# A change to a kernel

A Trainium2 kernel in Tile. Each change is traced through the code before it is run; then its result is given, and at the end why.

## The inputs

From the reference program:

~~~python
D_MODEL = 1024
BATCH = 1
SEQ = 512
DEPTH = 2
D_MIX = D_MODEL
CHUNK = 128
A_GROUPS = 4
A_WIDTH = D_MIX // 4
A_HEAD = A_WIDTH // A_GROUPS
B_GROUPS = 4
B_WIDTH = D_MIX // 4
CONV_W = 3
C_HEADS = 4
C_WIDTH = D_MIX // 2
C_HEAD = C_WIDTH // C_HEADS
ROPE_BASE = 10000.0
D_PROJ = 2 * A_WIDTH + 3 * B_WIDTH + 4 * C_WIDTH
D_FF = 2816
MACARON = 0.5
EPS = 1e-6
N_EVEN = (DEPTH + 1) // 2
N_ODD = DEPTH // 2
POOL_DIM = D_MODEL // 2
POOL_WINDOWS = (2, 4, 8, 16)
N_POOL_GROUPS = len(POOL_WINDOWS)
POOL_GROUP_DIM = POOL_DIM // N_POOL_GROUPS
MLA_HEADS = 8
QK_NOPE_DIM = 64
QK_ROPE_DIM = 32
QK_DIM = QK_NOPE_DIM + QK_ROPE_DIM
V_HEAD_DIM = 64
Q_LORA_RANK = 256
KV_LORA_RANK = 128
Q_BLOCK = 128
EVEN_IN_DIM = POOL_DIM + Q_LORA_RANK + KV_LORA_RANK + QK_ROPE_DIM
EVEN_MIX_DIM = POOL_DIM + MLA_HEADS * V_HEAD_DIM
LRU_WIDTH = D_MODEL
LRU_HEADS = 4
LRU_HEAD_DIM = LRU_WIDTH // LRU_HEADS
CONV_WIDTH = 4
LRU_C = 8.0
MEM_TOKENS = 256
MEM_HEADS = 4
RMS_EPS = 1e-6
def setup_inputs(seed=0):
    out = dict(first_inputs(seed))
    for name, value in second_inputs(seed + 1).items():
        if name != "x":
            out[name + "_2"] = value
    return out
def setup_inputs(seed=0):
    import zlib
    import numpy as np
    out = dict(_drawn_inputs(seed))
    spreads = {}
    factors = {'ev_norm_2': 4.138,
     'ev_pool_scale_2': 4.693,
     'ev_q_norm_2': 8.0,
     'ev_kv_norm_2': 8.0,
     'od_norm_2': 4.72,
     'od_b_rgate_2': 8.0,
     'od_b_igate_2': 8.0,
     'xa_norm_x_2': 8.0,
     'xa_norm_mem_2': 8.0,
     'ffn_norm_2': 3.138,
     'final_norm_2': 2.792}
    for name, (base, spread) in spreads.items():
        noise = np.random.default_rng([zlib.crc32(name.encode()), seed]).standard_normal(out[name].shape)
        drawn = base * np.exp(spread * noise) if base else spread * noise
        out[name] = __import__('jax').numpy.asarray(drawn.astype(out[name].dtype))
    for name, factor in factors.items():
        out[name] = (out[name] * factor).astype(out[name].dtype)
    return out
~~~

## The kernel

This version passes the check below. Parts that the changes do not touch are left out, as marked.

~~~python
import math
from contextlib import ExitStack
import numpy as np
import concourse.bass as bass
import concourse.tile as tile
from concourse import mybir
from concourse._compat import with_exitstack
F32 = mybir.dt.float32
F32R = mybir.dt.float32r
BF16 = mybir.dt.bfloat16
I32 = mybir.dt.int32
AF = mybir.ActivationFunctionType
ALU = mybir.AluOpType
AX = mybir.AxisListType
P = 128
S = 512
D = 1024
KC = D // P
NF = 22
PARTS = (range(0, 8), range(8, 15), range(15, 22))
M = 256
EPS = 1e-6
WINDOWS = (2, 4, 8, 16)
PAD = 16
_COLS = {}
_NCOL = 0
def _add_col(name, n):
    global _NCOL
    _COLS[name] = _NCOL
    _NCOL += n
for _l in range(2):
    for _n in ("ffn1", "mix", "ffn2"):
        _add_col(f"{_n}{_l}", 8)
    _add_col(f"vn{_l}", 2)
    _add_col(f"conv{_l}", 6)
    _add_col(f"gn{_l}", 4)
    _add_col(f"xax{_l}", 8)
    _add_col(f"xam{_l}", 8)
    _add_col(f"ffn{_l}", 8)
for _n, _k in (
    ("final", 8), ("ev", 8), ("ps", 4), ("qn", 2), ("kvn", 1), ("od", 8), ("oconv", 32),
    ("ocb", 8), ("obr", 8), ("obi", 8), ("lam", 8), ("final2", 8),
):
    _add_col(_n, _k)
@with_exitstack
def kernel_body(ctx: ExitStack, tc: tile.TileContext, A, out):
    nc = tc.nc
    V, SC, T, G = nc.vector, nc.scalar, nc.tensor, nc.gpsimd
    MUL, ADD, SUB, MAX, MIN = ALU.mult, ALU.add, ALU.subtract, ALU.max, ALU.min
    cp = ctx.enter_context(tc.tile_pool(name="cp", bufs=1))
    wp = ctx.enter_context(tc.tile_pool(name="wp", bufs=1))
    pp = ctx.enter_context(tc.tile_pool(name="pp", bufs=1))
    sp = ctx.enter_context(tc.tile_pool(name="sp", bufs=2))
    ps_p = ctx.enter_context(tc.tile_pool(name="ps_p", bufs=8, space=bass.MemoryType.PSUM))
    uid = [0]
    lab = ['i']
    def nm(s):
        uid[0] += 1
        return f"{s}_{lab[0]}_{uid[0]}"
    def page(tag, dt=F32, n=S):
        return pp.tile([P, n], dt, tag=tag, name=nm(tag))
    def scr(i, n=S):
        return sp.tile([P, n], F32, tag=f"s{i}", name=nm(f"s{i}"))
    def small(tag, n, bufs=2):
        return sp.tile([P, n], F32, tag=tag, name=nm(tag), bufs=bufs)
    def psum(n=S):
        return ps_p.tile([P, n], F32, tag="ps", name=nm("ps"))
    def const(name, n, dt=F32):
        t = cp.tile([P, n], dt, tag=name, name=name)
        nc.sync.dma_start(t, A[name])
        return t
    x = [cp.tile([P, S], F32, tag=f"x{k}", name=f"x{k}") for k in range(KC)]
    nc.sync.dma_start(x[0], A["x"][:, 0, :])
    cols = const("cols", _NCOL)
    ones = cp.tile([P, P], F32, tag="ones", name="ones")
    G.memset(ones, 1.0)
    late = {}
    def col(name, i=0):
        j = _COLS[name] + i
        return cols[:, j:j + 1]
    def load_late():
        for n, k in (("c_ident", P), ("c_rope", 3), ("c_corr", 4 * PAD)):
            late[n] = const(n, k)
        neg = scr(0, P)
        nc.sync.dma_start(neg, A["c_neg"])
        for n, src in (("ident16", late["c_ident"]), ("neg16", neg)):
            late[n] = cp.tile([P, P], BF16, tag=n, name=n)
            V.tensor_copy(late[n], src)
    def tt(o, a, b, op):
        V.tensor_tensor(o, a, b, op=op)
    def weight(src, n):
        raw = wp.tile([P, 1024], F32, tag="wr", name=nm("wr"), bufs=3)
        nc.sync.dma_start(raw[:, :n], src)
        hi = wp.tile([P, 1024], F32R, tag="wh", name=nm("wh"), bufs=5)
        lo = wp.tile([P, 1024], F32R, tag="wl", name=nm("wl"), bufs=5)
        SC.activation(hi[:, :n], raw[:, :n], AF.Copy)
        tt(lo[:, :n], raw[:, :n], hi[:, :n].bitcast(F32), SUB)
        return hi, lo
    def split(hi, lo, src):
        SC.activation(hi, src, AF.Copy)
        tt(lo, src, hi.bitcast(F32), SUB)
    def split_scaled(hi, lo, src, g):
        SC.activation(hi, src, AF.Identity, scale=g)
        V.scalar_tensor_tensor(lo, src, g, hi.bitcast(F32), op0=MUL, op1=SUB)
    def mm3(ps, a, b, start, stop):
        T.matmul(ps, lhsT=a[0], rhs=b[0], start=start, stop=False)
        T.matmul(ps, lhsT=a[0], rhs=b[1], start=False, stop=False)
        T.matmul(ps, lhsT=a[1], rhs=b[0], start=False, stop=stop)
    def mm(ps, a, b, start=True, stop=True):
        T.matmul(ps, lhsT=a, rhs=b, start=start, stop=stop)
    def chunk(w, k, n=P, base=0):
        return w[0][:, base + k * n:base + (k + 1) * n], w[1][:, base + k * n:base + (k + 1) * n]
    early = []
    def project(srcs, rhs, kcs, n=S):
        ws = [early.pop(0) if early else weight(s, len(kcs) * P) for s in srcs]
        pss = [psum(n) for _ in srcs]
        for i, k in enumerate(kcs):
            for w, ps in zip(ws, pss):
                mm3(ps, chunk(w, k), rhs[k], i == 0, i == len(kcs) - 1)
        return pss
    def project_rows(src2, lhs, toks):
        pss = [psum(256) for _ in toks]
        for half in range(2):
            w = weight(src2[half], 1024)
            for t, ps in zip(toks, pss):
                for k4 in range(4):
                    k = half * 4 + k4
                    a = (lhs[k][0][:, t * P:(t + 1) * P], lhs[k][1][:, t * P:(t + 1) * P])
                    mm3(ps, a, chunk(w, k4, 256), k == 0, k == KC - 1)
        return pss
    def project_steps(src, rhs, kcs, step, done):
        w, ps = weight(src, len(kcs) * P), psum()
        for i, k in enumerate(kcs):
            mm3(ps, chunk(w, k), rhs[k], i == 0, i == len(kcs) - 1)
            if i == len(kcs) - 1:
                done(ps)
            elif i % step == step - 1:
                yield
    class Pipe:
        def __init__(self):
            self.live = []
        def round(self, unit=None):
            self.live = [u for u in self.live if next(u, self) is not self]
            if unit is not None and next(unit, self) is not self:
                self.live.append(unit)
        def flush(self):
            while self.live:
                self.round()
    def rsqrt_of(o, v, t0, t1, y0):
        SC.activation(y0, v, AF.Abs_reciprocal_sqrt)
        V.scalar_tensor_tensor(t0, v, -0.5, y0, op0=MUL, op1=MUL)
        tt(t1, t0, y0, MUL)
        V.scalar_tensor_tensor(o, t1, 1.5, y0, op0=ADD, op1=MUL)
    class Norm:
        def __init__(self, dim, n=S):
            self.dim, self.n, self.acc = dim, n, None
        def add(self, src):
            if self.acc is None:
                self.acc = sp.tile([P, self.n], F32, tag="acc", name=nm("acc"), bufs=1)
                SC.activation(self.acc, src, AF.Square)
            else:
                sq = scr(0, self.n)
                SC.activation(sq, src, AF.Square)
                if self.pool:
                    G.tensor_tensor(self.acc, sq, self.acc, op=ADD)
                else:
                    tt(self.acc, self.acc, sq, ADD)
        done = None
        pool = False
        def get(self):
            if self.done is None:
                self.done = self.finish()
            return self.done
        def finish(self, o=None):
            n = self.n
            ps = psum(n)
            mm(ps, ones, self.acc)
            v, y0, t0, t1 = scr(0, n), scr(1, n), scr(2, n), scr(3, n)
            V.tensor_scalar(v, ps, 1.0 / self.dim, EPS, op0=MUL, op1=ADD)
            if o is None:
                o = sp.tile([P, S], F32, tag="rstd", name=nm("rstd"), bufs=2)[:, :n]
            rsqrt_of(o, v, t0, t1, y0)
            return o
    def to_cols(r, n, tag="rcol"):
        ps = psum(n)
        for j in range(n):
            mm(ps[:, j:j + 1], r[:, j * P:(j + 1) * P], late["c_ident"][:, 0:1])
        o = small(tag, n)
        V.tensor_copy(o, ps)
        return o
    def xg_tile(k, part, dt=F32R, n=S):
        return pp.tile([P, n], dt, tag=f"X{k}{part}", name=nm("xg"))
    def a_tile(k):
        return (pp.tile([P, S], F32R, tag=f"A{k}h", name=nm("ah")),
                pp.tile([P, S], F32R, tag=f"A{k}l", name=nm("al")))
    class State:
        xg = None
        norm = None
    st = State()
    def norm_chunk(k, gname, pool=False):
        if k == 0:
            st.norm = Norm(D)
            st.norm.pool = pool
            st.xg = [None] * KC
        if gname is not None:
            st.xg[k] = (xg_tile(k, "h"), xg_tile(k, "l"))
            split_scaled(st.xg[k][0], st.xg[k][1], x[k], col(gname, k))
        st.norm.add(x[k])
    def x_update(m, ps, coef, gname):
        V.scalar_tensor_tensor(x[m], ps, coef, x[m], op0=MUL, op1=ADD)
        norm_chunk(m, gname)
    def pair_steps(srcs, ys, kcs):
        ws, pss = [weight(s, KC * P) for s in srcs], [psum() for _ in srcs]
        for i, k in enumerate(kcs):
            for w, ps in zip(ws, pss):
                mm3(ps, chunk(w, k), ys[k], i == 0, i == len(kcs) - 1)
            yield pss
    def project_out(src, ys, kcs, gname, first=None, hook=None):
        lab[0] = lab[0] + "O"
        first = first or pair_steps(src[:2], ys, kcs)
        for pss in first:
            pass
        for m, ps in enumerate(pss):
            x_update(m, ps, 1.0, gname)
        for m in range(2, KC):
            if m == KC - 1 and hook is not None:
                hook()
            ps, = project([src[m]], ys, kcs)
            x_update(m, ps, 1.0, gname)
        return st.norm
    def final_norm(gname, r, k):
        V.scalar_tensor_tensor(x[k], x[k], col(gname, k), r.get(), op0=MUL, op1=MUL)
    def phase(n):
        lab[0] = n
    def ffn(rstd, w_gate, w_up, w_down, coef, gname, hook=None):
        base = lab[0]
        for pi, part in enumerate(PARTS):
            lab[0] = base + f"gu{pi}"
            if pi == 1 and hook is not None:
                hook()
            ys = []
            for i, f in enumerate(part):
                pg, pu = project([w_gate[f], w_up[f]], st.xg, range(KC))
                r = rstd.get()
                gs, sl, us, a = scr(0), scr(1), scr(2), scr(3)
                tt(gs, pg, r, MUL)
                SC.activation(sl, gs, AF.Silu)
                tt(us, pu, r, MUL)
                tt(a, us, sl, MUL)
                y = a_tile(i)
                split(y[0], y[1], a)
                ys.append(y)
            n = len(part)
            lab[0] = base + f"dn{pi}"
            for m in range(KC):
                ps, = project([w_down[m][:, part[0] * P:(part[-1] + 1) * P]], ys, range(n))
                if pi < len(PARTS) - 1:
                    V.scalar_tensor_tensor(x[m], ps, coef, x[m], op0=MUL, op1=ADD)
                else:
                    x_update(m, ps, coef, gname)
        return st.norm
    def first_mixer(l, rstd):
        w = A["w_in"][l]
        wv = A["w_in_v"][l]
        ys = [None] * KC
        vtok = [page(f"P{12 + j}") for j in range(4)]
        pss = project_rows(wv[1], st.xg, range(4))
        rstd = rstd.get()
        first_qk = project([w[10], w[14]], st.xg, range(KC))
        rcol = to_cols(rstd, 4)
        crs, srs = page("P0"), page("P1")
        for name, t in (("c_cos", crs), ("c_sin", srs)):
            c = scr(0)
            nc.sync.dma_start(c, A[name])
            tt(t, c, rstd, MUL)
        def values(half, pss):
            for j in range(4):
                SC.activation(vtok[j][:, half * 256:(half + 1) * 256], pss[j], AF.Identity,
                              scale=rcol[:, j:j + 1])
        values(0, pss)
        def rotated(ps, tag):
            a, b, o = scr(0), scr(1), page(tag)
            tt(a, ps, crs, MUL)
            tt(b[0:64], ps[64:128], srs[64:128], MUL)
            tt(b[64:128], ps[0:64], srs[0:64], MUL)
            tt(o, a, b, ADD)
            return o
        def retention(h):
            e = h % 2
            dec = page(f"P{16 + e}")
            nc.sync.dma_start(dec, A["c_dec"][h])
            pq, pk = first_qk if h == 0 else project([w[10 + h], w[14 + h]], st.xg, range(KC))
            qT = rotated(pq, f"P{2 + 2 * e}")
            kT = rotated(pk, f"P{3 + 2 * e}")
            pg, = project([w[22 + h]], st.xg, range(KC))
            gs, sg = scr(0), page(f"P{6 + e}")
            tt(gs, pg, rstd, MUL)
            SC.activation(sg, gs, AF.Silu)
            yield
            b0, b1 = page("B0", n=1024), page("B1", n=1024)
            sc = [b0[:, 0:512], b0[:, 512:896], b1[:, 0:256], b1[:, 512:640]]
            for j in range(4):
                n = S - j * P
                ps = psum(n)
                mm(ps, kT[:, j * P:(j + 1) * P], qT[:, j * P:])
                tt(sc[j], ps, dec[:, :n], MUL)
# ... lines 307 to 329 left out
        def gate_values():
# ... lines 331 to 347 left out
            wsr = pp.tile([P, S], F32, tag="A0h", name=nm("wsr"))
            ws, bb = (sp.tile([P, S], F32, tag="zq", name=nm("ws"), bufs=2) for _ in range(2))
# ... lines 350 to 404 left out
        pipe = Pipe()
# ... lines 406 to 412 left out
    def padded(tag):
        z = sp.tile([P, PAD + S], F32, tag=tag, name=nm(tag), bufs=2)
        G.memset(z[:, :PAD], 0.0)
        return z
    def inv_std(mv, n):
        v, y0, t0, t1, o = (small(f"iv{i}", 16) for i in range(5))
        V.tensor_scalar(v[:, :n], mv[:, 1:2 * n:2], EPS, None, op0=ADD)
        rsqrt_of(o[:, :n], v[:, :n], t0[:, :n], t1[:, :n], y0[:, :n])
        return o
    def mem_prep(l):
        raws, mg = [], []
        for i in range(2):
            t = page(f"B{i}", n=1024)
            nc.sync.dma_start(t.rearrange("p (k m) -> p k m", k=4), A["mem"][:, 4 * i:4 * i + 4, :])
            raws.append(t)
        acc = page("P15")
        for k in range(KC):
            raw = raws[k // 4][:, (k % 4) * M:(k % 4 + 1) * M]
            hl = page(f"P{k}", F32R)
            pair = (hl[:, 0:M], hl[:, M:2 * M])
            split_scaled(pair[0], pair[1], raw, col(f"xam{l}", k))
            mg.append(pair)
            if k % 2:
                two = raws[k // 4][:, (k % 4 - 1) * M:(k % 4 + 1) * M]
                if k == 1:
                    SC.activation(acc, two, AF.Square)
                else:
                    sq = page("P14")
                    SC.activation(sq, two, AF.Square)
                    tt(acc, acc, sq, ADD)
        ps = psum(M)
        mm(ps, ones, acc[:, :M], True, False)
        mm(ps, ones, acc[:, M:], False, True)
        a, b = page("P12"), page("P13")
        v, y0, t0, t1 = a[:, :M], a[:, M:], b[:, :M], b[:, M:]
        V.tensor_scalar(v, ps, 1.0 / D, EPS, op0=MUL, op1=ADD)
        r = page("B0", n=1024)[:, :M]
        rsqrt_of(r, v, t0, t1, y0)
        return mg, r
    def mem_kv(l, mg, r):
        rcol = to_cols(r, 2, "mcol")
        kk = [page(f"P{12 + i}") for i in range(4)]
        K = [kk[c // 2][:, (c % 2) * M:(c % 2 + 1) * M] for c in range(KC)]
        vv = [[page(f"P{16 + 2 * i + j}") for j in range(2)] for i in range(2)]
        kv[l] = (K, vv)
        for c in range(KC):
            ps, = project([A["xa_k"][l][c]], mg, range(KC), M)
            tt(K[c], ps, r, MUL)
            yield
        for q in range(4):
            pss = project_rows(A["xa_v"][l][q], mg, range(2))
            for i in range(2):
                SC.activation(vv[i][q // 2][:, (q % 2) * 256:(q % 2 + 1) * 256], pss[i], AF.Identity,
                              scale=rcol[:, i:i + 1])
            yield
    kv = {}
    def softmax_rows(ps, e):
        nb, sm, rc = (small(t, 1, 4) for t in ("nb", "sm", "rc"))
        V.reduce_max(out=nb, in_=ps, axis=AX.X, negate=True)
        SC.activation(e, ps, AF.Exp, bias=nb, accum_out=sm)
        V.reciprocal(rc, sm)
        V.tensor_scalar(e, e, rc, None, op0=MUL)
    def cross(l, rstd, gname):
        K, vv = kv[l]
        q, ys = {}, [None] * KC
        def query(c):
            def done(ps):
                q[c] = page(f"P{c}")
                V.scalar_tensor_tensor(q[c], ps, 1.0 / 16.0, rstd.get(), op0=MUL, op1=MUL)
            yield from project_steps(A["xa_q"][l][c], st.xg, range(KC), 4, done)
        def queries():
            for c in range(KC):
                yield from query(c)
                yield
        def unit(h, t, pT):
            ps = psum(M)
            for d in range(2):
                mm(ps, q[2 * h + d][:, t * P:(t + 1) * P], K[2 * h + d], d == 0, d == 1)
            e = scr(t % 2, M)
            softmax_rows(ps, e)
            yield
            yield
            pt = psum(M)
            for m in range(2):
                T.transpose(pt[:, m * P:(m + 1) * P], e[:, m * P:(m + 1) * P], late["c_ident"])
            SC.activation(
                pT.rearrange("p (m q) -> p m q", m=2)[:, :, t * P:(t + 1) * P],
                pt.rearrange("p (m q) -> p m q", m=2), AF.Copy)
            if t == 3:
                yield
                for d in range(2):
                    c = 2 * h + d
                    po = psum()
                    for m in range(2):
                        mm(po, vv[m][c // 4][:, (c % 4) * P:(c % 4 + 1) * P], pT[:, m * S:(m + 1) * S],
                           m == 0, m == 1)
                    ys[c] = a_tile(c)
                    split(ys[c][0], ys[c][1], po)
        qs = queries()
        for _ in range(5):
            next(qs, None)
        pipe = Pipe()
        for h in range(4):
            pT = page(f"B{h % 2}", n=1024)
            for t in range(4):
                pipe.round(unit(h, t, pT))
                next(qs, None)
        first = pair_steps(A["xa_o"][l][:2], ys, range(KC))
        for _ in range(3):
            next(first)
            next(first)
            pipe.round()
        return project_out(A["xa_o"][l], ys, range(KC), gname, first)
    def rotary_table():
        pos, ang, k0, k1 = scr(0), scr(1), scr(2), scr(3)
        posi = sp.tile([P, S], I32, tag="zq", name=nm("posi"), bufs=2)
        nc.sync.dma_start(posi, A["pos"])
        V.tensor_copy(pos, posi)
        V.tensor_scalar(ang, pos, late["c_rope"][:, 0:1], None, op0=MUL)
        V.tensor_scalar(k0, ang, 1.0 / (2.0 * math.pi), late["c_rope"][:, 1:2], op0=MUL, op1=ADD)
        big = 1.5 * 2.0 ** 23
        V.tensor_scalar(k1, k0, big, big, op0=ADD, op1=SUB)
        rem = 2.0 * math.pi
        for bits in (7, 7, 7, None):
            c = rem if bits is None else math.floor(rem * 2.0 ** (bits - 1 - math.floor(math.log2(rem)))) \
                / 2.0 ** (bits - 1 - math.floor(math.log2(rem)))
            rem -= c
            V.scalar_tensor_tensor(ang, k1, -c, ang, op0=MUL, op1=ADD)
        V.tensor_scalar(ang, ang, late["c_rope"][:, 2:3], 3.1415925, op0=ADD, op1=MIN)
        V.tensor_scalar(ang, ang, -3.1415925, None, op0=MAX)
        tab = sp.tile([P, PAD + S], F32, tag="zp", name=nm("tab"), bufs=2)[:, :S]
        SC.activation(tab, ang, AF.Sin)
        return tab
    def even_mixer(rstd, tab, gname):
        w = A["ev_w_in"]
        pcq = project([w[4], w[5]], st.xg, range(KC))
        rstd = rstd.get()
        nq = Norm(256)
        cq = []
        for c in range(2):
            t = scr(1)
            tt(t, pcq[c], rstd, MUL)
            pair = (page(f"P{5 + 2 * c}", F32R), page("P6" if c == 0 else "P0", F32R))
            split_scaled(pair[0], pair[1], t, col("qn", c))
            nq.add(t)
            cq.append(pair)
        pkv, pkr0 = project([w[6], w[7]], st.xg, range(KC))
        t = scr(1)
        tt(t, pkv, rstd, MUL)
        ckb = page("B0", F32R, 1024)
        ck = (ckb[:, 0:S], ckb[:, S:2 * S])
        split_scaled(ck[0], ck[1], t, col("kvn"))
        nkv = Norm(128)
        nkv.add(t)
        ktab, kt = scr(1), scr(2)
        tt(ktab, tab, rstd, MUL)
        tt(kt, pkr0, ktab, MUL)
        ys = [None] * KC
        pw = page("B1", n=1024)
        nc.sync.dma_start(pw[:, :512], A["pool_w"])
        nc.sync.dma_start(pw[:, 512:512 + P], A["c_dup"])
        def pool_in(g, ps):
            u = pp.tile([P, S], F32, tag=f"A{g}h", name=nm("u"))
            tt(u, ps, rstd, MUL)
            return u
        def pool(g, u):
            cur, step = u, 1
            while step < WINDOWS[g]:
                nxt = sp.tile([P, S], F32, tag="zq", name=nm("zq"), bufs=2)
                G.tensor_copy(nxt[:, :step], cur[:, :step])
                G.tensor_tensor(nxt[:, step:], cur[:, step:], cur[:, :S - step], op=ADD)
                cur, step = nxt, 2 * step
            G.tensor_tensor(cur[:, :PAD], cur[:, :PAD], late["c_corr"][:, g * PAD:(g + 1) * PAD], op=MUL)
            V.scalar_tensor_tensor(u, cur, 1.0 / WINDOWS[g], u, op0=MUL, op1=SUB)
        def pool_out(g, pooled):
            ps = psum()
            mm(ps, pw[:, g * P:(g + 1) * P], pooled)
            ys[g] = a_tile(g)
            split_scaled(ys[g][0], ys[g][1], ps, col("ps", g))
# ... lines 592 to 605 left out
        def latent_values():
            wv = weight(A["kv_v"], 512)
            for j in range(4):
                ps = psum()
                mm3(ps, (ck[0][:, j * P:(j + 1) * P], ck[1][:, j * P:(j + 1) * P]),
                    (wv[0][:, :512], wv[1][:, :512]), True, True)
                vt.append(xg_tile(1 + j // 2, "hl"[j % 2], F32))
                SC.activation(vt[j], ps, AF.Identity, scale=rkc[:, j:j + 1])
            kh.extend(xg_tile(0, e, F32) for e in "hl")
            for t in kh[2:]:
                SC.activation(t[64:128], kh[0][64:128], AF.Copy)
        wk = weight(A["kv_k"], 512)
        qh, po, wqs = {}, {}, {}
        def prepare(h):
# ... lines 620 to 630 left out
            qh[h] = pp.tile([P, S], F32, tag=("A6h", "A6l", "A7h", "A7l")[h % 4], name=nm("qh"))
            tt(qh[h], pq, qtab, MUL)
        def unit(pr, t):
            n = (t + 1) * P
            if 2 * n <= S:
                ps = psum(2 * n).rearrange("p (e k) -> p e k", e=2)
                pss = [ps[:, 0], ps[:, 1]]
            else:
                pss = [psum(n), psum(n)]
            for e in range(2):
                h = 2 * pr + e
                mm(pss[e], qh[h][:, t * P:n], kh[h % 4][:, :n], True, False)
                mm(pss[e][:, t * P:n], late["ident16"], late["neg16"], False, True)
            nb, sm, rc = (small(g, 2, 4) for g in ("nb2", "sm2", "rc2"))
            if 2 * n <= S:
                V.reduce_max(out=nb, in_=ps, axis=AX.X, negate=True)
            else:
                for e in range(2):
                    V.reduce_max(out=nb[:, e:e + 1], in_=pss[e], axis=AX.X, negate=True)
            exs = [scr(e, n) for e in range(2)]
            for e in range(2):
                SC.activation(exs[e], pss[e], AF.Exp, bias=nb[:, e:e + 1], accum_out=sm[:, e:e + 1])
            V.reciprocal(rc, sm)
            for e in range(2):
                V.tensor_scalar(exs[e], exs[e], rc[:, e:e + 1], None, op0=MUL)
            yield
            yield
            if 2 * n <= S:
                pt = psum(2 * n)
                pts = [pt[:, :n], pt[:, n:]]
            else:
                pts = [psum(n), psum(n)]
            for e in range(2):
                for j in range(t + 1):
                    T.transpose(pts[e][:, j * P:(j + 1) * P], exs[e][:, j * P:(j + 1) * P], late["c_ident"])
            if 2 * n <= S:
                both = scr(2)
                SC.activation(both[:, :2 * n], pt, AF.Copy)
                pt = [both[:, :n], both[:, n:2 * n]]
            else:
                pt = [scr(2, n), scr(3, n)]
                for e in range(2):
                    SC.activation(pt[e], pts[e], AF.Copy)
            yield
            if pr not in po:
                po[pr] = psum()
            for j in range(t + 1):
                for e in range(2):
                    h = 2 * pr + e
                    mm(po[pr][64 * e:64 * e + 64, t * P:n], vt[j][:, h * 64:(h + 1) * 64],
                       pt[e][:, j * P:(j + 1) * P], j == 0, j == t)
            if t == 1:
                ys[4 + pr] = a_tile(4 + pr)
                split(ys[4 + pr][0], ys[4 + pr][1], po[pr])
        prepare(0)
        prepare(1)
        last = project_steps(w[3], st.xg, range(KC), 4, lambda ps: pu.append(pool_in(3, ps)))
        next(last)
        pipe = Pipe()
        for pr in range(4):
            for i, t in enumerate((3, 0, 2, 1)):
                pipe.round(unit(pr, t))
                if pr == 0 and i == 0:
                    next(last, None)
                    latent_values()
                if i in (1, 2) and pr < 3:
                    prepare(2 * pr + 1 + i)
                if i == 1 and pr < 2:
                    pool(2 * pr, pu[2 * pr])
                    pool(2 * pr + 1, pu[2 * pr + 1])
                if i == 3 and 1 <= pr < 3:
                    pool_out(2 * pr - 2, pu[2 * pr - 2])
                    pool_out(2 * pr - 1, pu[2 * pr - 1])
        first = pair_steps(A["ev_w_out"][:2], ys, range(KC))
        for _ in range(3):
            next(first)
            next(first)
            pipe.round()
        pipe.flush()
        return project_out(A["ev_w_out"], ys, range(KC), gname, first)
    def odd_mixer(rstd, gname):
        w = A["od_w_in"]
        posi = sp.tile([P, S], I32, tag="acc", name=nm("posi"), bufs=1)
        nc.sync.dma_start(posi, A["pos"])
        pos, reset = scr(0), page("P16")
        V.tensor_copy(pos, posi)
        V.tensor_scalar(reset, pos, 0.0, 1e33, op0=ALU.is_equal, op1=MUL)
        lam = cols[:, _COLS["lam"]:_COLS["lam"] + 8]
        a, e, z, z2, s8 = (small(f"lm{i}", 8, 1) for i in range(5))
        c8, c8n = small("c8", 8, 1), small("c8n", 8, 1)
        SC.activation(a, lam, AF.Abs)
        SC.activation(e, a, AF.Exp, scale=-1.0)
        V.tensor_scalar(a, e, 2.0, None, op0=ADD)
        V.reciprocal(z, a)
        tt(z, z, e, MUL)
        tt(z2, z, z, MUL)
        V.tensor_scalar(s8, z2, 1.0 / 19.0, 1.0 / 17.0, op0=MUL, op1=ADD)
        for i in (15, 13, 11, 9, 7, 5, 3, 1):
            tt(s8, s8, z2, MUL)
            V.tensor_scalar(s8, s8, 1.0 / i, None, op0=ADD)
        tt(s8, s8, z, MUL)
        V.tensor_scalar(a, lam, -1.0, 0.0, op0=MUL, op1=MAX)
        V.scalar_tensor_tensor(s8, s8, 2.0, a, op0=MUL, op1=ADD)
        V.tensor_scalar(c8, s8, -8.0, -1e-30, op0=MUL, op1=MIN)
        V.tensor_scalar(c8n, c8, -1.0, None, op0=MUL)
        xt = [page(f"P{i}") for i in (4, 5, 6, 7, 12, 13, 14, 15)]
        ys = [None] * KC
        def branch(h):
            cs = (2 * h, 2 * h + 1)
            for c, ps in zip(cs, project([w[8 + c] for c in cs], st.xg, range(KC))):
                z = padded("zp")
                tt(z[:, PAD:], ps, rstd.get(), MUL)
                for i in range(4):
                    src = z[:, PAD - 3 + i:PAD - 3 + i + S]
                    wcol = col("oconv", 8 * i + c)
                    if i == 0:
                        V.tensor_scalar(xt[c], src, wcol, col("ocb", c), op0=MUL, op1=ADD)
                    else:
                        V.scalar_tensor_tensor(xt[c], src, wcol, xt[c], op0=MUL, op1=ADD)
                ys[c] = a_tile(c)
                split(ys[c][0], ys[c][1], xt[c])
            yield
            yield
            wg = weight(A["od_gates"][h], 1024)
            ri = []
            for gate in range(2):
                for m in range(2):
                    ps = psum()
                    for k in range(2):
                        mm3(ps, chunk(wg, 4 * gate + 2 * m + k), ys[2 * h + k], k == 0, k == 1)
                    if h % 2 == 0:
                        t = page(f"P{2 * gate + m}")
                    elif gate + m < 2:
                        t = page(f"P{17 + 2 * gate + m}")
                    else:
                        t = sp.tile([P, S], F32, tag="zq", name=nm("zq"), bufs=2)
                    SC.activation(t, ps, AF.Sigmoid, bias=col("obi" if gate else "obr", 2 * h + m))
                    ri.append(t)
            pgs = project([w[c] for c in cs], st.xg, range(KC))
            ge = page(f"B{h % 2}", n=1024)
            th, a2, m2 = {}, {}, {}
            aa = {}
            for m in range(2):
                c, r, i = 2 * h + m, ri[m], ri[2 + m]
                G.tensor_tensor(r, r, reset, op=ADD)
                G.tensor_tensor(i, i, xt[c], op=MUL)
                aa[m], th[m], a2[m], m2[m] = scr(0), scr(1), scr(2), scr(3)
                SC.activation(aa[m], r, AF.Exp, scale=c8[:, c:c + 1])
                SC.activation(th[m], r, AF.Tanh, scale=c8n[:, c:c + 1])
                SC.activation(a2[m], aa[m], AF.Square)
                V.scalar_tensor_tensor(m2[m], a2[m], 1.0, th[m], op0=ADD, op1=MUL)
                V.tensor_scalar(m2[m], m2[m], 0.0, None, op0=MAX)
            for m in range(2):
                c, i = 2 * h + m, ri[2 + m]
                SC.activation(m2[m], m2[m], AF.Sqrt)
                tt(i, i, m2[m], MUL)
                V.tensor_tensor_scan(xt[c], aa[m], i, 0.0, op0=MUL, op1=ADD)
            for m in range(2):
                c, i = 2 * h + m, ri[2 + m]
                gs = scr(3)
                tt(gs, pgs[m], rstd.get(), MUL)
                SC.activation(ge[:, m * S:(m + 1) * S], gs, AF.Gelu_apprx_tanh)
                tt(i, ge[:, m * S:(m + 1) * S], xt[c], MUL)
                ys[c] = a_tile(c)
                split(ys[c][0], ys[c][1], i)
        pipe = Pipe()
        for h in range(4):
            pipe.round(branch(h))
        first = pair_steps(A["od_w_out"][:2], ys, range(KC))
        while pipe.live:
            pipe.round()
        m = []
        return project_out(A["od_w_out"], ys, range(KC), gname, first, lambda: m.append(mem_prep(1))), m
    early += [weight(A["f1_gate"][0][0], 1024)]
    for k in range(1, KC):
        nc.sync.dma_start(x[k], A["x"][:, k, :])
        if k == 1:
            early += [weight(A["f1_up"][0][0], 1024)]
        norm_chunk(k - 1, "ffn10")
    norm_chunk(KC - 1, "ffn10")
    r = st.norm
    mem = []
    for l in range(2):
        phase(f"f1{l}")
        r = ffn(r, A["f1_gate"][l], A["f1_up"][l], A["f1_down"][l], 0.5, f"mix{l}",
                load_late if l == 0 else None)
        phase(f"mix{l}")
        r = first_mixer(l, r)
        phase(f"f2{l}")
        r = ffn(r, A["f2_gate"][l], A["f2_up"][l], A["f2_down"][l], 0.5, "ffn11" if l == 0 else None,
                (lambda: mem.append((mem_prep(0), rotary_table()))) if l == 1 else None)
    phase("kv0")
    steps = mem_kv(0, *mem[0][0])
    for _ in range(2):
        next(steps)
    for k in range(KC):
        final_norm("final", r, k)
        norm_chunk(k, "ev", True)
        next(steps)
    for _ in steps:
        pass
    r = st.norm
    for l in range(2):
        if l == 0:
            phase("ev")
            r = even_mixer(r, mem[0][1], "xax0")
        else:
            phase("od")
            r, m = odd_mixer(r, "xax1")
            phase("kv1")
            for i, _ in enumerate(mem_kv(1, *m[0])):
                if i == 0:
                    r.get()
        phase(f"xa{l}")
        r = cross(l, r, f"ffn{l}")
        phase(f"g{l}")
        r = ffn(r, A["g_gate"][l], A["g_up"][l], A["g_down"][l], 1.0, "od" if l == 0 else None)
    for k in range(KC):
        final_norm("final2", r, k)
        nc.sync.dma_start(out[:, k, :], x[k])
def _fm(w):
    k, m = w.shape
    return np.ascontiguousarray(w.reshape(k // P, P, m // P, P).transpose(2, 1, 0, 3)).reshape(m // P, P, k)
def _tm(w):
    m = w.shape[1]
    return np.ascontiguousarray(
        w.reshape(2, 4, P, m // 256, 256).transpose(3, 0, 2, 1, 4)).reshape(m // 256, 2, P, 1024)
def _pc(v):
    return v.reshape(-1, P).T
def _rows(v, n=P):
    return np.ascontiguousarray(np.broadcast_to(v.reshape(1, -1), (n, v.size)))
def _constants():
    c = {}
    c["c_ident"] = np.eye(P, dtype=np.float32)
    c["c_tri"] = np.triu(np.ones((P, P), np.float32))
    c["c_neg"] = np.where(np.arange(P)[None, :] <= np.arange(P)[:, None], 0.0, -1e30).astype(np.float32)
    dup = np.zeros((P, P), np.float32)
# ... lines 868 to 874 left out
    rope[64:, 0] = np.tile(inv, 4)
    phase = np.zeros(P)
    phase[:96] = math.pi / 2
    phase[96:112] = math.pi
    rope[:, 1] = phase / (2 * math.pi)
    rope[:, 2] = phase
    c["c_rope"] = rope
    corr = np.ones((4, PAD), np.float32)
    for g, w in enumerate(WINDOWS):
        corr[g] = w / np.minimum(np.arange(PAD) + 1, w)
# ... lines 885 to 901 left out
    def put(name, v):
        v = _pc(v)
        cols[:, _COLS[name]:_COLS[name] + v.shape[1]] = v
# ... lines 905 to 927 left out
    def each(f, w):
        return np.stack([f(v) for v in w])
# ... lines 930 to 966 left out
def kernel(**inputs):
# ... lines 968 to 972 left out
    for name, a in arrays.items():
        feed[f"in_{name}_dram"] = a
        aps[name] = nc.dram_tensor(f"in_{name}_dram", a.shape, mybir.dt.from_np(a.dtype), kind="ExternalInput").ap()
    out = nc.dram_tensor("out_0_dram", (P, KC, S), F32, kind="ExternalOutput").ap()
# ... lines 977 to 982 left out
~~~

## The check

Each version is built for the chip and then run in the instruction-level simulator with its race detector on. The run must end, and the outputs must be finite and agree with the reference within bounds. A version can fail by a data race, a semaphore race, a deadlock, NaN or inf, wrong values, a read of memory that it has not written, or a refusal by the build. The simulator fills memory that was never written with NaN and refuses most reads of bytes that still belong to an earlier tile. Tile gives a tile its slot at its first write; tiles of one tag take their slots in the order in which the code first writes them, while other ready work may be reordered; a deadlock over slots is found when the kernel is built. The race detector takes semaphore waits and drains, with what follows from them, as order. Queue order serves between TensorE's matmuls and transposes, except in the row-tile case below; on another engine it does not order a compute instruction's write after an earlier compute instruction's read, whatever the distance. It also counts as data races, when nothing orders them, two engines on one PSUM bank and 32-partition quadrant, reads included; two matmuls from different row tiles of one tiling mode into one bank and quadrant; and two Pool instructions in which different Q7 cores both read or both write the same 16 partitions, the cores being counted from each operand's start partition. A wait on an engine's compute instruction covers its earlier compute instructions. Most reads of SBUF or PSUM bytes last written under another tensor's name are refused, padding included.

## Change 1, to the kernel above

~~~diff
--- before.py
+++ after.py
@@ -1,5 +1,6 @@
 import math
 from contextlib import ExitStack
+from functools import partial
 import numpy as np
 import concourse.bass as bass
 import concourse.tile as tile
@@ -20,6 +21,8 @@
 PARTS = (range(0, 8), range(8, 15), range(15, 22))
 M = 256
 EPS = 1e-6
+FINAL_POOL = 2
+FINAL_M = 4
 WINDOWS = (2, 4, 8, 16)
 PAD = 16
 _COLS = {}
@@ -72,8 +75,11 @@
     x = [cp.tile([P, S], F32, tag=f"x{k}", name=f"x{k}") for k in range(KC)]
     nc.sync.dma_start(x[0], A["x"][:, 0, :])
     cols = const("cols", _NCOL)
-    ones = cp.tile([P, P], F32, tag="ones", name="ones")
-    G.memset(ones, 1.0)
+    one = scr(0, P)
+    G.memset(one, 1.0)
+    ones_r = cp.tile([P, P], F32R, tag="ones", name="ones")
+    V.tensor_copy(ones_r, one)
+    ones = ones_r.bitcast(F32)
     late = {}
     def col(name, i=0):
         j = _COLS[name] + i
@@ -88,13 +94,18 @@
             V.tensor_copy(late[n], src)
     def tt(o, a, b, op):
         V.tensor_tensor(o, a, b, op=op)
-    def weight(src, n):
+    def weight(src, n, cuts=(), between=None):
         raw = wp.tile([P, 1024], F32, tag="wr", name=nm("wr"), bufs=3)
-        nc.sync.dma_start(raw[:, :n], src)
+        cuts = list(zip((0,) + cuts, cuts + (n,)))
+        for a, b in cuts:
+            nc.sync.dma_start(raw[:, a:b], src[:, a:b])
         hi = wp.tile([P, 1024], F32R, tag="wh", name=nm("wh"), bufs=5)
         lo = wp.tile([P, 1024], F32R, tag="wl", name=nm("wl"), bufs=5)
-        SC.activation(hi[:, :n], raw[:, :n], AF.Copy)
-        tt(lo[:, :n], raw[:, :n], hi[:, :n].bitcast(F32), SUB)
+        for a, b in cuts:
+            SC.activation(hi[:, a:b], raw[:, a:b], AF.Copy)
+            tt(lo[:, a:b], raw[:, a:b], hi[:, a:b].bitcast(F32), SUB)
+            if a == 0 and between is not None:
+                between()
         return hi, lo
     def split(hi, lo, src):
         SC.activation(hi, src, AF.Copy)
@@ -174,7 +185,13 @@
         def finish(self, o=None):
             n = self.n
             ps = psum(n)
-            mm(ps, ones, self.acc)
+            if o is not None:
+                mm(ps, ones, self.acc)
+            else:
+                hi, lo = (sp.tile([P, n], F32R, tag=f"s{i}", name=nm("sh")) for i in (1, 2))
+                split(hi, lo, self.acc)
+                mm(ps, ones_r, hi, True, False)
+                mm(ps, ones_r, lo, False, True)
             v, y0, t0, t1 = scr(0, n), scr(1, n), scr(2, n), scr(3, n)
             V.tensor_scalar(v, ps, 1.0 / self.dim, EPS, op0=MUL, op1=ADD)
             if o is None:
@@ -232,7 +249,7 @@
         V.scalar_tensor_tensor(x[k], x[k], col(gname, k), r.get(), op0=MUL, op1=MUL)
     def phase(n):
         lab[0] = n
-    def ffn(rstd, w_gate, w_up, w_down, coef, gname, hook=None):
+    def ffn(rstd, w_gate, w_up, w_down, coef, gname, hook=None, end=None):
         base = lab[0]
         for pi, part in enumerate(PARTS):
             lab[0] = base + f"gu{pi}"
@@ -252,8 +269,14 @@
                 ys.append(y)
             n = len(part)
             lab[0] = base + f"dn{pi}"
+            if pi == len(PARTS) - 1 and end is not None:
+                tc.keep_in_program_order(SC.preload_act_table(AF.Abs_reciprocal_sqrt))
             for m in range(KC):
-                ps, = project([w_down[m][:, part[0] * P:(part[-1] + 1) * P]], ys, range(n))
+                src = w_down[m][:, part[0] * P:(part[-1] + 1) * P]
+                if pi == len(PARTS) - 1 and m >= KC - FINAL_M and end is not None:
+                    end(m, weight(src, n * P), ys, n)
+                    continue
+                ps, = project([src], ys, range(n))
                 if pi < len(PARTS) - 1:
                     V.scalar_tensor_tensor(x[m], ps, coef, x[m], op0=MUL, op1=ADD)
                 else:
@@ -473,12 +496,25 @@
         V.reciprocal(rc, sm)
         V.tensor_scalar(e, e, rc, None, op0=MUL)
     def cross(l, rstd, gname):
-        K, vv = kv[l]
+        raw, vv = kv[l]
         q, ys = {}, [None] * KC
+        K = []
+        for c in range(KC):
+            kt = pp.tile([P, S], F32R, tag=f"A{4 + c // 2}{'hl'[c % 2]}", name=nm("kt"))
+            K.append((kt[:, :M], kt[:, M:]))
+            split(*K[c], raw[c])
+        vh = {}
+        def values(h):
+            pair = [page(f"P{12 + 2 * (h % 2) + i}", F32R) for i in range(2)]
+            vh[h] = [t.rearrange("p (m d) -> p m d", m=2) for t in pair]
+            for m in range(2):
+                split(vh[h][0][:, m], vh[h][1][:, m], vv[m][h // 2][:, (h % 2) * 256:(h % 2 + 1) * 256])
         def query(c):
             def done(ps):
-                q[c] = page(f"P{c}")
-                V.scalar_tensor_tensor(q[c], ps, 1.0 / 16.0, rstd.get(), op0=MUL, op1=MUL)
+                q[c] = (page(f"P{2 * (c % 4)}", F32R), page(f"P{2 * (c % 4) + 1}", F32R))
+                t = scr(2)
+                V.scalar_tensor_tensor(t, ps, 1.0 / 16.0, rstd.get(), op0=MUL, op1=MUL)
+                split(*q[c], t)
             yield from project_steps(A["xa_q"][l][c], st.xg, range(KC), 4, done)
         def queries():
             for c in range(KC):
@@ -487,7 +523,8 @@
         def unit(h, t, pT):
             ps = psum(M)
             for d in range(2):
-                mm(ps, q[2 * h + d][:, t * P:(t + 1) * P], K[2 * h + d], d == 0, d == 1)
+                qd = q[2 * h + d]
+                mm3(ps, (qd[0][:, t * P:(t + 1) * P], qd[1][:, t * P:(t + 1) * P]), K[2 * h + d], d == 0, d == 1)
             e = scr(t % 2, M)
             softmax_rows(ps, e)
             yield
@@ -495,17 +532,16 @@
             pt = psum(M)
             for m in range(2):
                 T.transpose(pt[:, m * P:(m + 1) * P], e[:, m * P:(m + 1) * P], late["c_ident"])
-            SC.activation(
-                pT.rearrange("p (m q) -> p m q", m=2)[:, :, t * P:(t + 1) * P],
-                pt.rearrange("p (m q) -> p m q", m=2), AF.Copy)
+            hi, lo = (o.rearrange("p (m q) -> p m q", m=2)[:, :, t * P:(t + 1) * P] for o in pT)
+            split(hi, lo, pt.rearrange("p (m q) -> p m q", m=2))
             if t == 3:
                 yield
                 for d in range(2):
                     c = 2 * h + d
                     po = psum()
                     for m in range(2):
-                        mm(po, vv[m][c // 4][:, (c % 4) * P:(c % 4 + 1) * P], pT[:, m * S:(m + 1) * S],
-                           m == 0, m == 1)
+                        mm3(po, [v[:, m, d * P:(d + 1) * P] for v in vh[h]],
+                            [o[:, m * S:(m + 1) * S] for o in pT], m == 0, m == 1)
                     ys[c] = a_tile(c)
                     split(ys[c][0], ys[c][1], po)
         qs = queries()
@@ -513,15 +549,19 @@
             next(qs, None)
         pipe = Pipe()
         for h in range(4):
-            pT = page(f"B{h % 2}", n=1024)
+            pT = (page("B0", F32R, 1024), page("B1", F32R, 1024))
+            values(h)
             for t in range(4):
                 pipe.round(unit(h, t, pT))
-                next(qs, None)
-        first = pair_steps(A["xa_o"][l][:2], ys, range(KC))
-        for _ in range(3):
-            next(first)
-            next(first)
-            pipe.round()
+                if h < 3:
+                    next(qs, None)
+                    continue
+                if t == 0:
+                    first = pair_steps(A["xa_o"][l][:2], ys, range(KC))
+                next(first)
+        pipe.round()
+        next(first)
+        pipe.flush()
         return project_out(A["xa_o"][l], ys, range(KC), gname, first)
     def rotary_table():
         pos, ang, k0, k1 = scr(0), scr(1), scr(2), scr(3)
@@ -718,7 +758,7 @@
         lam = cols[:, _COLS["lam"]:_COLS["lam"] + 8]
         a, e, z, z2, s8 = (small(f"lm{i}", 8, 1) for i in range(5))
         c8, c8n = small("c8", 8, 1), small("c8n", 8, 1)
-        SC.activation(a, lam, AF.Abs)
+        tc.keep_in_program_order(SC.activation(a, lam, AF.Abs))
         SC.activation(e, a, AF.Exp, scale=-1.0)
         V.tensor_scalar(a, e, 2.0, None, op0=ADD)
         V.reciprocal(z, a)
@@ -801,12 +841,13 @@
             pipe.round()
         m = []
         return project_out(A["od_w_out"], ys, range(KC), gname, first, lambda: m.append(mem_prep(1))), m
-    early += [weight(A["f1_gate"][0][0], 1024)]
+    early += [weight(A["f1_gate"][0][0], 1024, (256,), partial(norm_chunk, 0, "ffn10"))]
     for k in range(1, KC):
         nc.sync.dma_start(x[k], A["x"][:, k, :])
         if k == 1:
             early += [weight(A["f1_up"][0][0], 1024)]
-        norm_chunk(k - 1, "ffn10")
+        else:
+            norm_chunk(k - 1, "ffn10")
     norm_chunk(KC - 1, "ffn10")
     r = st.norm
     mem = []
@@ -830,6 +871,62 @@
     for _ in steps:
         pass
     r = st.norm
+    last_ws = []
+    def last_chunks(m, w, ys, n):
+        last_ws.append(w)
+        if m < KC - 1:
+            return
+        ms = range(KC - FINAL_M, KC)
+        for k in range(FINAL_POOL):
+            SC.activation(x[k], x[k], AF.Identity, scale=col("final2", k))
+        H = S // 2
+        sqs = {}
+        def product(i, m):
+            c = slice(i * H, (i + 1) * H)
+            ps = psum(H)
+            for k in range(n):
+                mm3(ps, chunk(last_ws[m - ms[0]], k), (ys[k][0][:, c], ys[k][1][:, c]), k == 0, k == n - 1)
+            tt(x[m][:, c], ps, x[m][:, c], ADD)
+            sqs[i] = scr(0, H)
+            SC.activation(sqs[i], x[m][:, c], AF.Square)
+            if m < KC - 1:
+                tt(st.norm.acc[:, c], st.norm.acc[:, c], sqs[i], ADD)
+        def norm(i):
+            ps = psum(H)
+            mm(ps, ones, st.norm.acc[:, i * H:(i + 1) * H], True, False)
+            mm(ps, ones, sqs[i], False, True)
+            v, y0, t0, t1 = scr(1, H), scr(2, H), scr(3, H), sqs[i]
+            o = sp.tile([P, S], F32, tag="rstd", name=nm("rstd"), bufs=2)[:, :H]
+            V.tensor_scalar(v, ps, 1.0 / D, EPS, op0=MUL, op1=ADD)
+            rsqrt_of(o, v, t0, t1, y0)
+            return o
+        def finish(i, o):
+            c = slice(i * H, (i + 1) * H)
+            if i == 0:
+                res = [wp.tile([P, 1024], F32, tag="wr", name=nm("wr"), bufs=3) for _ in range(2)]
+            else:
+                res = [page(f"B{j}", n=1024) for j in range(2)]
+            res = [r.rearrange("p (k t) -> p k t", k=4) for r in res]
+            done = set()
+            for k in (*range(FINAL_POOL, KC), *range(FINAL_POOL)):
+                r = res[k // 4][:, k % 4]
+                if k < FINAL_POOL:
+                    G.tensor_tensor(r, x[k][:, c], o, op=MUL)
+                else:
+                    V.scalar_tensor_tensor(r, x[k][:, c], col("final2", k), o, op0=MUL, op1=MUL)
+                done.add(k)
+                if k ^ 1 in done:
+                    j = k & ~1
+                    nc.sync.dma_start(out[:, j:j + 2, c], res[j // 4][:, j % 4:j % 4 + 2])
+        for m in ms:
+            product(0, m)
+        product(1, ms[0])
+        o = norm(0)
+        for m in ms[1:]:
+            if m == ms[-1]:
+                finish(0, o)
+            product(1, m)
+        finish(1, norm(1))
     for l in range(2):
         if l == 0:
             phase("ev")
@@ -844,10 +941,8 @@
         phase(f"xa{l}")
         r = cross(l, r, f"ffn{l}")
         phase(f"g{l}")
-        r = ffn(r, A["g_gate"][l], A["g_up"][l], A["g_down"][l], 1.0, "od" if l == 0 else None)
-    for k in range(KC):
-        final_norm("final2", r, k)
-        nc.sync.dma_start(out[:, k, :], x[k])
+        r = ffn(r, A["g_gate"][l], A["g_up"][l], A["g_down"][l], 1.0, "od" if l == 0 else None,
+                end=last_chunks if l == 1 else None)
 def _fm(w):
     k, m = w.shape
     return np.ascontiguousarray(w.reshape(k // P, P, m // P, P).transpose(2, 1, 0, 3)).reshape(m // P, P, k)
~~~

### Trace

1. Hunks in order.
   - Import `partial`; constants `FINAL_POOL = 2`, `FINAL_M = 4`.
   - `ones`: memset into `one` (tag s0), copied to F32R `ones_r`; `ones` is its F32 bitcast.
   - `weight`: column cuts and a callback; tags wr (3), wh and wl (5).
   - `Norm.finish`: hi in s1, lo in s2, two F32R matmuls when `o is None`.
   - `ffn`: `end`, a table preload, last four down-projections handed over.
   - `cross`: K split into A4..A7, V into P12..P15, q into P0..P7, both B pages as `pT`; new tail schedule.
   - `odd_mixer`: one activation kept in order.
   - Start: cut weight; `norm_chunk(0)` moved.
   - `last_chunks`: half-width products, norms, output DMAs through wr and B pages.

2. `ones`. `G.memset(one, 1.0)` writes all 128 columns and `V.tensor_copy(ones_r, one)` writes all of `ones_r`, so every later read, by F32R or bitcast, sees 1.0. It stays one [P, P] 4-byte tile in cp. The s0 slot frees after the copy.

3. `weight`. With `cuts=()` the list is [(0, n)], which is the old code. With (256,) it is [(0,256),(256,1024)]; both ranges are loaded, converted and subtracted. `between` fires once, at a == 0, giving `norm_chunk(0)`. Is a chunk repeated or lost? At k=1 the up weight is queued; k=2..7 run chunks 1..6; the trailing call runs 7. Eight chunks, each once, and `x[0]` and `cols` were loaded above.

4. `finish`. `split(hi, lo, self.acc)`, then hi with start and lo with stop: the sum is ones·acc. Both operands are F32R, written by ScalarE and VectorE. Slots: hi then y0 in s1, lo then t0 in s2, two bufs each; hi and lo are released by the matmuls before y0 and t0 need a second slot.

5. Can the new split close a slot cycle through tag acc (bufs=1)? In `odd_mixer`, `posi` takes acc, and its DMA needs the old acc released, whose reader `finish` is written later, in `branch`. The chain is posi → old acc → split → s1, s2. `pos` sits in s0 behind posi, and v in s0 comes after pos, but the split needs neither. The lo subtraction is ready without `pos`, so it may go ahead of `V.tensor_copy(pos, posi)` on VectorE. No cycle.
   In `even_mixer`, `nkv.add` waits for nq's acc. Its input t holds one s1 slot; ktab holds the other until kt is made, then y0 can take it. kt holds one s2 slot and t0 the other. Lines 592 to 605, which call the norms there, are unseen; the printed lines show no cycle.

6. Kept instructions. `SC.activation(a, lam, AF.Abs)` reads only `cols`. Could holding it in ScalarE order block? Earlier ScalarE work is g0's splits and squares, none waiting on `posi`; the new split comes after it on ScalarE and does not precede it. The preload before the last down phase has no printed data input. Whether `keep_in_program_order` and `preload_act_table` exist, and whether the former acts across engines, no printed line settles.

7. `cross`, K. c=0..7 take A4h, A4l, ..., A7l; each tile holds hi in columns 0:256 and lo in 256:512. `raw[c]` (P12..P15) is read before `values(0)` claims P12 and P13. Does `a_tile(c)` collide? ys[4] uses A4 (K[0], K[1], head 0); ys[5] A5 (head 1); ys[6] A6 (head 2); ys[7] A7 (head 3). Head 3's scores are emitted in rounds 12..15, its ys in round 18. Each K pair is dead by then.

8. q. Each query takes two `next` calls, so c is finished by call 2c+2. Five calls precede round 0, one follows each of rounds 0..11: 17 calls, at least the 16 needed. c=3 finishes after round 2 (head 1 starts at 4); c=5 after round 6 (head 2 at 8); c=7 after round 10 (head 3 at 12). Reuse: q[4] takes P0, P1 after round 4, when q[0]'s reads (rounds 0..3) are written; q[6] takes q[2]'s pages after round 8, when rounds 4..7 are past. In `done`, `rstd.get()` runs before t's first write, so lo and t0 precede t in s2.

9. `pT` and V. Both B pages now serve every head with bufs=1. Unit (0,3) starts at round 3, idles at 4, transposes at 5, multiplies at 6. Unit (1,0) starts at 4 and writes its `pT` at 6. Is the old one still needed? `self.live` keeps age order, so (0,3)'s product is emitted first in round 6 and the new write waits on its release. V: values(2) before round 8 reuses P12, P13 (head 0's product in round 6); values(3) before round 12, head 1's product in round 10. Indices: `vv[m][h // 2]` columns (h%2)*256 + d*128 equal the old c//4 and (c%4)*128. The `split` out of `pt` has ScalarE read first and VectorE consume `hi`, so the two PSUM reads are ordered; the PSUM page of the Trainium skill makes unordered reads by two engines in one bank and quadrant a collision.

10. Tail. `first` steps k=0..3 after rounds 12..15; k=4 after round 16; k=5..7 in `project_out` after the flush. ys[0..3] exist from rounds 6 and 10, ys[4..5] from 14, ys[6..7] from 18, inside the flush. None is read as None, and `pss` is set by the remaining yields.

11. `last_chunks`. n=7, so weights are 896 columns; four are held among five wh and wl slots. `st.norm` holds squares of x[0..3], taken before x[0] and x[1] are scaled by final2, so the mean square is of unscaled values. product(0,4..7) adds squares 4, 5, 6 to half 0 of acc and leaves 7 in `sqs[0]`; the two matmuls sum both. product(1,4) uses the other s0 slot while `sqs[0]` is live, and frees it by its add. `t1 = sqs[0]` is overwritten only after the matmul. finish(0) precedes product(1,7), and reads x[7] half 0 only, already complete. coef 1.0 is the plain add.

12. `finish` outputs. k runs 2..7, 0, 1; pairs (2,3), (4,5), (6,7), (0,1) each go out once, j even, `res[j//4]` slots j%4 and +1, both written. For k<2 Pool multiplies SBUF by SBUF starting at partition 0, and x already carries final2, so it is not applied twice. finish(0) uses two of three wr slots, free once the raws are converted; finish(1) uses B0 and B1, whose last readers are cross's products. Space does not grow: no new tag, and no tag gets a larger tile or more bufs.

13. Forecast. The riskiest new access is the single-buffered `pT`, closed by the age order of `self.live` in round 6; next is the split behind tag acc in `odd_mixer`, closed by its using only s1 and s2. Every followed read has an earlier writer and the arithmetic keeps its value. What remains is the unseen builder behaviour of the kept instructions. The version should pass.

Verdict before the run: it passes the check (chance of passing: 80 in 100).

### Result

The version passed the check.

## Why change 1 passed

A near version read memory that it had not written, or went out of bounds:

~~~text
RuntimeError: Attempt to read data for sbuf tensor wr_g1dn2_4690_24432 (id: 3871) accessed memory that's potentially conflicting with
  - wr_g1dn2_4662_24218 (line 98, id: 3851)
~~~

From that version to this one:

~~~diff
--- before.py
+++ after.py
@@ -22,5 +22,5 @@
 M = 256
 EPS = 1e-6
-FINAL_POOL = 3
+FINAL_POOL = 2
 FINAL_M = 4
 WINDOWS = (2, 4, 8, 16)
@@ -908,4 +908,5 @@
                 res = [page(f"B{j}", n=1024) for j in range(2)]
             res = [r.rearrange("p (k t) -> p k t", k=4) for r in res]
+            done = set()
             for k in (*range(FINAL_POOL, KC), *range(FINAL_POOL)):
                 r = res[k // 4][:, k % 4]
@@ -914,6 +915,8 @@
                 else:
                     V.scalar_tensor_tensor(r, x[k][:, c], col("final2", k), o, op0=MUL, op1=MUL)
-                if k % 2:
-                    nc.sync.dma_start(out[:, k - 1:k + 1, c], res[k // 4][:, k % 4 - 1:k % 4 + 1])
+                done.add(k)
+                if k ^ 1 in done:
+                    j = k & ~1
+                    nc.sync.dma_start(out[:, j:j + 2, c], res[j // 4][:, j % 4:j % 4 + 2])
         for m in ms:
             product(0, m)
~~~

The easiest place to break is the paired store in `finish`. One DMA sends `res[j // 4][:, j % 4:j % 4 + 2]`, so it reads two chunks, while `for k in (*range(FINAL_POOL, KC), *range(FINAL_POOL))` writes the Pool chunks last.

The near version had `FINAL_POOL = 3` and stored at every odd k. Its order was 3, 4, 5, 6, 7, 0, 1, 2. At k=3 it stored chunks 2 and 3 together, although chunk 2 comes last. In half 0 `res` takes `wr` slots, so the chunk-2 bytes still belonged to an earlier raw weight. The message fits: a read of `wr_g1dn2_4690_24432` meets bytes of `wr_g1dn2_4662_24218`. It does not print the chunk, but chunk 2 is the only one that a store reads before its write: at k=5, 7 and 1 both chunks are already written. The rule comes from the check: most reads of bytes that still belong to an earlier tile are refused.

Now the order is 2 to 7, then 0, 1, and a store waits for `if k ^ 1 in done`. Stores follow k=3, 5, 7 and 1, each after both writes are written in the code, so Tile can track them as dependencies. With `FINAL_POOL = 2` the old odd test would also store complete pairs; with 3 the `done` test alone would store 2 and 3 after k=2. Either edit alone is not run.

On a chip. No chip run of this version is shown, and a pass in the simulator leaves that open.

The trace in hindsight. The forecast was right. Step 12 decided it: "k runs 2..7, 0, 1" and "both written" are the facts that the near version broke at chunk 2. Step 13 ranked `pT` and tag acc as riskiest and did not name the paired store, so its ranking missed the place that had failed, though step 12's check there was sound.

The recount agrees: 17 query calls, products in rounds 6, 10, 14 and 18, 896 weight columns.

The pass settles that the builder accepts `keep_in_program_order` and `preload_act_table` here, left open in step 6, and that no slot deadlock is found, including around lines 592 to 605, which step 5 could not see.

To carry over. When one DMA stores a pair of chunks and the loop that writes them is reordered, list the order for the actual constant and check that both halves are written before the store, above all where the staging tile reuses slots of an older tag.
